# A change to a kernel

A Trainium2 kernel in Tile for eight cores. Each change is traced through the code before it is run; then its result is given, and at the end why.

## The inputs

From the reference program:

~~~python
D_MODEL = 1024
BATCH = 1
SEQ = 1024
DEPTH = 1
PLE_DIM = 256
D_CONF = D_MODEL // 2
D_SC = D_MODEL // 2
N_GROUPS_CONF = 8
N_GROUPS_SC = 8
CONF_KERNEL = 31
SC_KERNEL = 3
FFN_KERNEL = 3
D_FF = 2816
EPS = 1e-6
W_IN_COLS = 2 * D_CONF + 3 * D_SC + 2 * D_MODEL
GRID_W = 64
CTX_LEN = 256
D_MIX = D_MODEL
D_ATTN = D_MIX // 2
D_POOL = D_MIX - D_ATTN
MLA_HEADS = 4
QK_NOPE_DIM = 128
QK_ROPE_DIM = 64
QK_HEAD_DIM = QK_NOPE_DIM + QK_ROPE_DIM
V_HEAD_DIM = D_ATTN // MLA_HEADS
Q_LORA_RANK = 256
KV_LORA_RANK = 128
ROPE_AXIS_DIM = QK_ROPE_DIM // 2
ROPE_BASE = 10000.0
POOL_WINDOWS = (2, 4, 8, 16)
POOL_GROUPS = len(POOL_WINDOWS)
POOL_GROUP_DIM = D_POOL // POOL_GROUPS
Q_BLOCK = 128
NORM_EPS = 1e-6
OFF_CQ = 0
OFF_CKV = OFF_CQ + Q_LORA_RANK
OFF_KR = OFF_CKV + KV_LORA_RANK
OFF_GA = OFF_KR + QK_ROPE_DIM
OFF_PIN = OFF_GA + D_ATTN
OFF_GP = OFF_PIN + D_POOL
D_IN_PROJ = OFF_GP + D_POOL
_drawn_inputs = setup_float32
def setup_float32(seed=0):
    out = dict(first_inputs(seed))
    for name, value in second_inputs(seed + 1).items():
        if name != "x":
            out[name + "_2"] = value
    return out
def setup_float32(seed=0):
    import zlib
    import numpy as np
    out = dict(_drawn_inputs(seed))
    spreads = {}
    factors = {'b_gate': 8.0,
     'conv_a_b': 4.79,
     'ln_a_g': 3.21,
     'ln_a_b': 8.0,
     'conv_f_b': 6.214,
     'g_ple': 7.987,
     'ctx_2': 8.0,
     'c_ctx_2': 8.0,
     'b_mod_2': 5.488,
     'norm_g_2': 3.107,
     'q_lora_g_2': 8.0,
     'w_uq_2': 4.478,
     'kv_lora_g_2': 8.0,
     'q_norm_g_2': 8.0,
     'k_norm_g_2': 8.0,
     'pool_scale_2': 4.412}
    for name, (base, spread) in spreads.items():
        noise = np.random.default_rng([zlib.crc32(name.encode()), seed]).standard_normal(out[name].shape)
        drawn = base * np.exp(spread * noise) if base else spread * noise
        out[name] = __import__('jax').numpy.asarray(drawn.astype(out[name].dtype))
    for name, factor in factors.items():
        out[name] = (out[name] * factor).astype(out[name].dtype)
    return out
def setup_inputs():
    return {k: jnp.asarray(v).astype(jnp.bfloat16) for k, v in setup_float32(0).items()}
~~~

## The kernel

This version passes the check below. Parts that the changes do not touch are left out, as marked.

~~~python
import numpy as np
from concourse import mybir, bass
from concourse.replica_groups import PhysicalAddress, get_dma_mask_from_physical, logical_to_physical_core_id
BF = mybir.dt.bfloat16
FP = mybir.dt.float32
HF = mybir.dt.float16
I32 = mybir.dt.int32
ACT = mybir.ActivationFunctionType
OP = mybir.AluOpType
AX = mybir.AxisListType
EPS = 1e-6
ALL8 = ("core_a", "core_b", "hbm")
GROUPS = [list(range(8))]
FS = 352
def input_shard_spec():
    return {
        "p": (None, None, ALL8, None),
        "ctx_2": (None, ALL8, None),
        "w_mod_2": (None, None, ALL8),
        "w_down": (None, ALL8, None),
        "conv_f_w": (None, None, ALL8),
        "conv_f_b": (None, ALL8),
    }
# ... lines 24 to 46 left out
def _rot():
    m = np.zeros((128, 128), np.float16)
    for b in (0, 64):
        for h in (0, 32):
            for i in range(16):
                m[b + h + 16 + i, b + h + i] = -1.0
                m[b + h + i, b + h + 16 + i] = 1.0
    return m
def kernel(tc, ins, outs):
    nc = tc.nc
    pid = nc.partition_id()
    tab_d = nc.inline_tensor(_tables(), name="tables")
    rot_d = nc.inline_tensor(_rot(), name="rotm")
    with tc.sbuf_pool(name="sb", bufs=1) as sb, tc.sbuf_pool(name="wp", bufs=11) as wp:
        _body(tc, nc, pid, tab_d, rot_d, sb, wp, ins, outs)
def _body(tc, nc, pid, tab_d, rot_d, sb, wp, ins, outs):
    V, S, G, T = nc.vector, nc.scalar, nc.gpsimd, nc.tensor
    cur = {"p": sb}
    E = mybir.EngineType
    order = tc.manual_schedule(engines={E.Activation, E.Pool, E.SP, E.PE})
    order.__enter__()
    def st(shape, dt, name):
        return cur["p"].tile(shape, dt, name=name)
    def bcast(ap, n):
        return ap.unsqueeze(2).to_broadcast([ap.shape[0], ap.shape[1], n])
    def midb(ap, k):
        return ap.unsqueeze(1).to_broadcast([ap.shape[0], k, ap.shape[1]])
    def kview(ap, cols):
        return ap.rearrange("(k p) n -> p k n", p=128)[:, :, cols]
    W = {}
    def preload(name):
        S.preload_act_table_set(name)
    TANH, LNEXP, GELU = "exp_and_others", "natural_log_exp_and_others", "gelu_apprx_tanh_and_others"
    t = wp.tile([128, 4096], BF, name="w_in512", tag="w")
    W["in512"] = t[:].rearrange("p (k n) -> p k n", k=8)
    S.dma_start(out=W["in512"][:, 0:4, :], in_=kview(ins["w_in"][0], slice(512, 1024))[:, 0:4, :])
# ... lines 83 to 91 left out
    G.affine_select(out=ident[:], in_=ones[:], pattern=[[1, 128]], compare_op=OP.is_equal, fill=0.0, base=0,
                    channel_multiplier=-1)
# ... lines 94 to 101 left out
    def onesc(v, name):
        t = st([128, 128], BF, name)
        V.memset(t[:], v)
        return t
# ... lines 106 to 112 left out
    def wload(key, src, k, n):
        t = wp.tile([128, 4096], BF, name="w_" + key, tag="w")
        v = t[:, 0 : k * n].rearrange("p (k n) -> p k n", k=k)
        nc.sync.dma_start(out=v, in_=src)
        W[key] = v
    rows = {t: 0 for t in "ABCD"}
    def vec(t, key, ap):
        n = ap.shape[0]
        r = rows[t]
        nc.sync.dma_start(out=pvs_[t][r : r + n, 0 : ap.shape[1]], in_=ap)
        col[key] = (t, r)
        rows[t] = r + n
        assert rows[t] <= 128, rows
    def vrow(t, key, ap):
        vec(t, key, ap.rearrange("(r c) -> r c", c=128))
    def flatw(key):
        return ins[key][0].rearrange("k (t c) -> (k t) c", c=128)
# ... lines 130 to 132 left out
    tab = st([128, 1025], FP, "tab")
# ... lines 134 to 146 left out
    def win(c0):
        wload("in%d" % c0, kview(w_in, slice(c0, c0 + 512)), 8, 512)
# ... lines 149 to 188 left out
    mod_w = wp.tile([128, 4096], BF, name="mod_w", tag="w")[:, 0:3072].rearrange("p (k n) -> p k n", k=8)
# ... lines 190 to 193 left out
    for i in range(2):
        t = wp.tile([128, 4096], BF, name="w_up%d" % i, tag="w")
        W["up%d" % i] = t[:, 0 : 8 * FS].rearrange("p (k h n) -> p k h n", k=4, h=2)
    def load_up(i):
        for h in range(2):
            nc.sync.dma_start(out=W["up%d" % i][:, :, h, :], in_=w_up[:, 4 * i : 4 * i + 4, h, bass.ds(pid * FS, FS)])
# ... lines 200 to 202 left out
    PS = None
    ring = {"mm": 0, "st": 0}
    def bankv(b):
        return PS[:, 512 * b : 512 * b + 512]
    def pt(n, w, dt=FP, b=None):
        if PS is None:
            t = psp.tile([128, 512], FP, name="mm", tag="mm")[:]
        else:
            if b is None:
                b = ring["mm"] % 6
                ring["mm"] += 1
            t = bankv(b)
        v = t if dt == FP else t.bitcast(dt)
        return v[:, 0 : n * w].rearrange("p (n w) -> p n w", n=n)
    def stat(w, n=1, b=None):
        if PS is None:
            t = pss.tile([128, 512], FP, name="st", tag="st")[:]
        else:
            if b is None:
                b = 6 + ring["st"] % 2
                ring["st"] += 1
            t = bankv(b)
        return t[:, 0:w] if n == 1 else t[:, 0 : n * w].rearrange("p (n w) -> p n w", n=n)
    def mm(out, pairs):
        n = len(pairs)
        for i, (a, b) in enumerate(pairs):
            T.matmul(out, a, b, start=(i == 0), stop=(i == n - 1))
    def zmm(key, mt, out, rhs, K=8):
        w = W[key]
        mm(out, [(w[:, k, mt * 128 : mt * 128 + 128], rhs(k)) for k in range(K)])
    def rsqrt(out, in_, eps, scale=None):
        rws, n = out.shape[0], out.shape[1]
        v, y2 = (sb.tile([128, 130], FP, name="nt%d" % i, tag="nt%d" % i, bufs=2)[0:rws, 0:n] for i in range(2))
        if scale is None:
            V.tensor_scalar(v, in_, eps, None, OP.add)
        else:
            V.tensor_scalar(v, in_, scale, eps, OP.mult, OP.add)
        V.tensor_scalar(y2.bitcast(I32), v.bitcast(I32), 1, None, OP.logical_shift_right)
        V.tensor_scalar(out.bitcast(I32), y2.bitcast(I32), -1.0, 1597463007.0, OP.mult, OP.add)
# ... lines 242 to 245 left out
    def lnexp(out, in_, bias):
        sh = list(out.shape)
        t = sb.tile([128, 512], FP, name="lnt", tag="lnt", bufs=2)[0 : sh[0], 0 : int(np.prod(sh[1:]))]
        if len(sh) == 3:
            t = t.rearrange("p (a b) -> p a b", a=sh[1])
        S.activation(t, in_, ACT.Ln, bias=bias)
        S.activation(out, t, ACT.Exp, scale=-0.5)
    pvT = {t: sb.tile([128, 128], FP, name="pvT" + t) for t in "ABCD"}
    def pv_ready(t):
        ps = pt(1, 128, BF)[:, 0, :]
        T.transpose(ps, pvs_[t][:], ident[:])
        V.tensor_copy(pvT[t][:], ps)
    def pcol(key, i=0, n=1):
        t, r = col[key]
        return pvT[t][:, r + i : r + i + n]
    ssx = st([128, 2], FP, "ssx")
    V.memset(ssx[:], 1.0)
# ... lines 263 to 266 left out
    lx = st([128, 2], FP, "lx")
    S.activation(lx[:], ssx[:], ACT.Ln, scale=1.0 / 1024, bias=epsc[:, 0:1])
    S.activation(rx[:], lx[:], ACT.Exp, scale=-0.5)
    preload(TANH)
    dm = st([128, 128], HF, "dm")
    V.tensor_scalar(dm[:], ident16[:], rx[:, 0:1], None, OP.mult)
    dh = st([32, 32], HF, "dh")
    V.tensor_scalar(dh[:], ident16[0:32, 0:32], rx[0:32, 1:2], tab[0:32, 0:1], OP.mult, OP.mult)
    hT = st([128, 8, 160], HF, "hT")
    xT = st([128, 8, 128], BF, "xT")
    pv_ready("A")
    for g in range(4):
        ps = pt(2, 160)
# ... lines 280 to 283 left out
        if g == 3:
            for i in range(2):
                S.activation(hT[:, 6 + i, :], ps[:, i, :], ACT.Copy, scale=pcol("g_mix", 6 + i))
        else:
            V.tensor_tensor(hT[:, 2 * g : 2 * g + 2, :], ps, bcast(pcol("g_mix", 2 * g, 2), 160), OP.mult)
    pv_ready("B")
    big0 = sb.tile([128, 16384], BF, name="big0", tag="big")
    da = big0[:, 0 : 31 * 512].rearrange("p (t c w) -> p t c w", t=31, c=4)
    for ct in range(3):
        G.affine_select(out=da[:, :, ct, :], in_=bcast(pvT["B"][:, ct : ct + 121 : 4], 128),
                        pattern=[[0, 31], [1, 128]], compare_op=OP.is_equal, fill=0.0, base=0, channel_multiplier=-1)
    db = st([128, 12, 128], BF, "db")
    G.affine_select(out=db[:], in_=bcast(pcol("conv_b_w", 0, 12), 128), pattern=[[0, 12], [1, 128]],
                    compare_op=OP.is_equal, fill=0.0, base=0, channel_multiplier=-1)
# ... lines 298 to 300 left out
    lng_h = sb.tile([128, 8], FP, name="lng_h")
# ... lines 302 to 305 left out
    for g in range(2):
        ps = pt(2, 158)
        for i in range(2):
            zmm("in512", 2 * g + i, ps[:, i, :], lambda k: hT[:, k, 2:160])
        S.activation(tg[:, 2 * g : 2 * g + 2, :], ps, ACT.Tanh, scale=0.5)
    for g in range(2):
        ps = pt(2, 158)
        for i in range(2):
            zmm("in0", 2 * g + i, ps[:, i, :], lambda k: hT[:, k, 2:160])
        V.scalar_tensor_tensor(a[:, 2 * g : 2 * g + 2, :], tg[:, 2 * g : 2 * g + 2, :], 1.0, ps, OP.add, OP.mult)
    ps = pt(8, 128, BF)
    for k in range(8):
        T.transpose(ps[:, k, :], x_main[:, k * 128 : k * 128 + 128], ident[:])
    S.copy(xT[:], ps)
    scc = st([128, 4, 130], HF, "scc")
    cv = st([128, 4, 130], HF, "cv")
    scb = st([128, 4, 128], HF, "scb")
    for g in range(2):
        ps = pt(2, 130)
        for i in range(2):
            zmm("in1536", 2 * g + i, ps[:, i, :], lambda k: hT[:, k, 30:160])
        S.copy(scc[:, 2 * g : 2 * g + 2, :], ps)
    c = st([128, 4, 128], FP, "c")
    c16 = st([128, 4, 128], HF, "c16")
    def conva(ct0, n):
        ps = pt(n, 128)
        for i in range(n):
            ct = ct0 + i
            r = col["conv_a_b"][1] + ct
            for k in range(31):
                T.matmul(ps[:, i, :], da[:, k, ct, :], a[:, ct, k : k + 128], start=(i == 0 and k == 0), stop=False)
            T.matmul(ps[:, i, :], pvs_["D"][:], ident2[:, r : r + 1].to_broadcast([128, 128]), start=False, stop=(i == n - 1))
        S.activation(c[:, ct0 : ct0 + n, :], ps, ACT.Copy, scale=0.5)
        S.copy(c16[:, ct0 : ct0 + n, :], c[:, ct0 : ct0 + n, :])
    for k in range(31):
        for ct, e in ((3, V),):
# ... lines 342 to 347 left out
    for g in range(2):
        ps = pt(2, 130)
        for i in range(2):
            zmm("in2048", 2 * g + i, ps[:, i, :], lambda k: hT[:, k, 30:160])
        V.tensor_tensor(cv[:, 2 * g : 2 * g + 2, :], scc[:, 2 * g : 2 * g + 2, :], ps, OP.mult)
    conva(2, 1)
    S.copy(c16[:, 3:4, :], c[:, 3:4, :])
    ps = pt(4, 128)
    for i in range(4):
        zmm("in1024", i, ps[:, i, :], lambda k: hT[:, k, 32:160])
    S.copy(scb[:], ps)
    s16 = st([128, 4, 128], BF, "s16")
    ps = pt(4, 128)
    for ct in range(4):
        mm(ps[:, ct, :], [(db[:, k * 4 + ct, :], cv[:, ct, k : k + 128]) for k in range(3)])
    V.tensor_tensor(s16[:], scb[:], ps, OP.mult)
    tga = st([128, 8, 128], HF, "tga")
    tgb = st([128, 8, 128], HF, "tgb")
    def gates(off, half, dst):
        ps = pt(4, 128)
        w = W["in%d" % (2560 + off + 512 * half)]
        for mt in range(4):
            r = col["b_gate"][1] + off // 128 + half * 4 + mt
            for k in range(8):
                T.matmul(ps[:, mt, :], w[:, k, mt * 128 : mt * 128 + 128], hT[:, k, 32:160],
                         start=(mt == 0 and k == 0), stop=False)
            T.matmul(ps[:, mt, :], pvs_["D"][:], ident[:, r : r + 1].to_broadcast([128, 128]), start=False, stop=(mt == 3))
        S.activation(dst[:, 4 * half : 4 * half + 4, :], ps, ACT.Tanh, scale=0.5)
    cur["p"] = sb
    ct_ = st([128, 16], FP, "ct_")
# ... lines 378 to 385 left out
    mean = stat(128)
    mm(mean, [(o512[:], c16[:, k, :]) for k in range(4)])
    V.tensor_tensor(c[:], c[:], midb(mean, 4), OP.subtract)
    sq = st([128, 4, 128], BF, "sq")
    S.activation(sq[:], c[:], ACT.Square)
    gates(0, 0, tga)
    var = stat(128)
    mm(var, [(o512[:], sq[:, k, :]) for k in range(4)])
    rs = st([128, 128], FP, "rs_ln")
    rsqrt(rs[:], var, EPS)
    V.tensor_tensor(c[:], c[:], midb(rs[:], 4), OP.mult)
    gates(1024, 0, tgb)
    ta = st([128, 4, 128], HF, "ta")
    as16 = st([128, 4, 128], HF, "as16")
    for ct in range(4):
        S.activation(ta[:, ct, :], c[:, ct, :], ACT.Tanh, scale=lng_h[:, ct : ct + 1], bias=lng_h[:, 4 + ct : 5 + ct])
        V.tensor_scalar(c[:, ct, :], c[:, ct, :], pcol("ln_a_g", ct), pcol("ln_a_b", ct), OP.mult, OP.add)
    V.scalar_tensor_tensor(as16[:], ta[:], 1.0, c[:], OP.add, OP.mult)
    gates(0, 1, tga)
    pv_ready("C")
    cc = pcol("c_2", 0, 16)
    S.activation(ct_[:], cc, ACT.Tanh, scale=0.5)
    V.scalar_tensor_tensor(ct_[:], ct_[:], 1.0, cc, OP.add, OP.mult)
    V.tensor_scalar(cs[:].rearrange("p k j -> p j k"), ct_[:].rearrange("p (j k) -> p j k", j=2), 0.5, None, OP.mult)
# ... lines 410 to 416 left out
    for g in range(2):
        es = slice(4 * g, 4 * g + 4)
        pb = pt(4, 128)
        for i in range(4):
            zmm("bout", 4 * g + i, pb[:, i, :], lambda k: s16[:, k, :], K=4)
        V.scalar_tensor_tensor(m2[:, es, :], tgb[:, es, :], 1.0, pb, OP.add, OP.mult)
    ps = pt(3, 2)
    for m in range(3):
        mm(ps[:, m, :], [(mod_w[:, k, m * 128 : m * 128 + 128], cs[:, k, :]) for k in range(8)])
    V.tensor_copy(modl[:].rearrange("p (m j) -> p m j", j=2), ps)
    for g in range(2):
        es = slice(4 * g, 4 * g + 4)
        pa = pt(4, 128)
        for i in range(4):
            zmm("aout", 4 * g + i, pa[:, i, :], lambda k: as16[:, k, :], K=4)
        V.scalar_tensor_tensor(m1[:, es, :], tga[:, es, :], 1.0, pa, OP.add, OP.mult)
        V.scalar_tensor_tensor(m16[:, es, :], m1[:, es, :], 0.5, m2[:, es, :], OP.mult, OP.add)
    preload(LNEXP)
    cur["p"] = sb
    ps = pt(8, 32)
# ... lines 437 to 442 left out
    x1 = sb.tile([128, 8, 128], FP, name="x1", tag="x13")
# ... lines 444 to 447 left out
    big1 = sb.tile([128, 2, 2, 8, 512], HF, name="big1", tag="big")
# ... lines 449 to 451 left out
    with tc.collective(replica_groups=GROUPS, shared_outs=[h2g, rsg[:], modg[:]], sems=6) as cx:
        inc3 = cx.remote_dma_broadcast_einops(modg[:], modl[:], remote_sem=cx.sems[5], repeat="R p f -> S p R f")
        wops = {}
        def wo(q, k0, k1):
            if k0 == 0:
                wops[q] = pt(2, 128)
            w = W["wo%d" % (q // 2)]
            for k in range(k0, k1):
                for i in range(2):
                    mt = 2 * (q % 2) + i
                    T.matmul(wops[q][:, i, :], w[:, k, mt * 128 : mt * 128 + 128], m16[:, k, :],
                             start=(k == 0 and i == 0), stop=(k == 7 and i == 1))
        for q in range(4):
            es = slice(2 * q, 2 * q + 2)
            if q == 0:
                wo(0, 0, 4)
# ... lines 468 to 472 left out
            ps = wops[q]
            V.scalar_tensor_tensor(x1[:, es, :], ps, 0.5, xT[:, es, :], OP.mult, OP.add)
            V.tensor_tensor(h2[:, es, :], x1[:, es, :], bcast(pcol("g_ffn", 2 * q, 2), 128), OP.mult)
            if q == 0:
                V.tensor_copy(W["up1"][:, 0, :, 0], h2[:, 0, 0:2])
                load_up(1)
            S.activation(sqt[:, es, :], x1[:, es, :], ACT.Square)
            for k in range(2 * q, 2 * q + 2):
                T.matmul(ss, o1024[:], sqt[:, k, :], start=(k == 0), stop=(k == 7))
            inc = cx.remote_dma_broadcast_einops(h2g[:, q], h2[:, es, :].rearrange("p k w -> p (k w)"),
                                                 remote_sem=cx.sems[q], repeat="R p f -> S p R f")
        lnexp(rs2[:], ss, epsc[:, 0:1])
# ... lines 485 to 495 left out
    dn = wp.tile([128, 4096], BF, name="w_dn", tag="w")[:, 0:3072].rearrange("p (k n) -> p k n", k=3)
# ... lines 497 to 500 left out
    for i in range(2):
        wload("out%d" % i, kview(ins["w_out_2"][0], slice(512 * i, 512 * i + 512)), 8, 512)
    wload("ple", ins["w_ple"][0].rearrange("(k p) n -> p k n", p=128), 2, 1024)
    nc.sync.dma_start(out=tab[:, 1:], in_=tv[bass.ds(pid, 1), :, 1:].rearrange("a p f -> (a p) f"))
    for i in range(2):
        wload("pg%d" % i, kview(ins["w_ple_gate"][0], slice(512 * i, 512 * i + 512)), 8, 512)
    w2 = ins["w_in_2"][0]
    t = wp.tile([128, 4096], BF, name="w2a", tag="w")
    wq = t[:].rearrange("p (k n) -> p k n", k=8)
    nc.sync.dma_start(out=wq[:, :, 0:448], in_=kview(w2, slice(0, 448)))
    nc.sync.dma_start(out=wq[:, :, 448:512], in_=kview(w2, slice(384, 448)))
    wload("pin", kview(w2, slice(960, 1472)), 8, 512)
    t = wp.tile([128, 4096], BF, name="wsm", tag="w")
    wuq = t[:, 0:1536].rearrange("p (k n) -> p k n", k=2)
    wukv = t[:, 1536:2560]
    wpool = t[:, 2560:3072].rearrange("p (g n) -> p g n", g=4)
    rotm = t[:, 3072:3200].bitcast(HF)
    nc.sync.dma_start(out=wuq, in_=ins["w_uq_2"][0].rearrange("(k p) n -> p k n", p=128))
    nc.sync.dma_start(out=wukv, in_=ins["w_ukv_2"][0])
    nc.sync.dma_start(out=wpool, in_=ins["w_pool_2"][0].rearrange("g p n -> p g n"))
    nc.sync.dma_start(out=rotm, in_=rot_d[:, :])
    cur["p"] = sb
    mod = sb.tile([128, 24, 2], FP, name="mod")
    scg = sb.tile([128, 8, 2], FP, name="scg")
    hh = st([128, 8, 128], HF, "hh")
    hhc = st([128, 8, 33], HF, "hhc")
    cbs = st([128, 68], FP, "cbs")
# ... lines 528 to 541 left out
    MW = (128, 128, 96)
    def up_mm(ps, mt, h, c, ks):
        w = MW[mt]
        for k in ks:
            T.matmul(ps[0:w, :], W["up%d" % (k // 4)][:, k % 4, h, 128 * mt : 128 * mt + w],
                     h2g[:, k // 2, 4 * c : 4 * c + 4, (k % 2) * 128 : (k % 2) * 128 + 128],
                     start=(k == 0), stop=(k == 7))
    def cfw(k, mt):
        return pcol("cfw%d" % k, mt) if mt < 2 else pcol("cfwt", k)
    def gate_copy(pg, pv, mt, c):
        w = MW[mt]
        o = 512 * c
        V.tensor_tensor(gs[0:w, mt, 2 + o : 514 + o], pg[0:w, :], rsg[0:w, o : o + 512], OP.mult)
        vc = s2.tile([128, 512], HF, name="vc", tag="vc", bufs=2)
        vs = s2.tile([128, 512], HF, name="vs", tag="vs", bufs=4)
        S.copy(vc[0:w, :], pv[0:w, :])
        G.tensor_tensor(vs[0:w, :], vc[0:w, :], rsg[0:w, o : o + 512], OP.mult)
        return vs
    def gate_conv(mt, c):
        w = MW[mt]
        o = 512 * c
        fg = s2.tile([128, 512], FP, name="fg", tag="fg", bufs=2)
        ge = s2.tile([128, 512], HF, name="ge", tag="ge", bufs=2)
        b = pcol("cfb", mt) if mt < 2 else pcol("cfb2")
        S.activation(fg[0:w, :], gs[0:w, mt, o : o + 512], ACT.Identity, scale=cfw(0, mt)[0:w], bias=b[0:w])
        for k in (1, 2):
            V.scalar_tensor_tensor(fg[0:w, :], gs[0:w, mt, o + k : o + k + 512], cfw(k, mt)[0:w], fg[0:w, :],
                                   OP.mult, OP.add)
        S.activation(ge[0:w, :], fg[0:w, :], ACT.Gelu_apprx_tanh)
        return ge
    def gate_mul(ge, vs, mt, c):
        w = MW[mt]
        o = 512 * c
        V.tensor_tensor(ff[0:w, mt, o : o + 512], ge[0:w, :], vs[0:w, :], OP.mult)
    def bank():
        return pt(1, 512)[:, 0, :]
    def modulation():
        V.tensor_tensor(mod[:], modg[:].rearrange("p r (m j) -> p (r m) j", j=2), bcast(pcol("bmod", 0, 24), 2), OP.add)
# ... lines 580 to 588 left out
        for g in range(2):
            ps = stat(128, 4)
            for i in range(4):
                dg = s2.tile([128, 128], HF, name="dg", tag="dg", bufs=8)
                V.tensor_scalar(dg[:], ident16[:], mod[:, 16 + 4 * g + i, 0:1], None, OP.mult)
                mm(ps[:, i, :], [(ones[:], dg[:])])
            S.copy(gB[:, 512 * g : 512 * g + 512], ps.rearrange("p n w -> p (n w)"))
    order.__exit__(None, None, None)
    order = tc.manual_schedule(engines={E.Activation, E.Pool, E.PE, E.DVE, E.SP})
# ... lines 598 to 608 left out
        for h, ps in enumerate((pg, pv)):
# ... lines 610 to 617 left out
    def fold(e, ks):
        for g in range(2):
            for k in ks:
                e.tensor_tensor(wog[g][:, k, :], W["out%d" % g][:, k, :], gB[:, 512 * g : 512 * g + 512], OP.mult)
    fold(G, range(6))
    PC = ((0, 4), (4, 2), (6, 2))
    def piece(h, p):
        m0, n = PC[p]
        v = big1[:, h].rearrange("p a r f -> p (a r f)")[:, 1024 * m0 : 1024 * (m0 + n)]
        return v.rearrange("p (r f) -> p r f", r=8)
    part = [piece(0, p) for p in range(3)]
    red = [piece(1, p) for p in range(3)]
    with tc.collective(replica_groups=GROUPS, shared_outs=red, sems=3) as cx:
        for p, c in ((0, 0), (1, 0), (0, 1), (1, 1), (2, 0), (2, 1)):
            m0, n = PC[p]
            for i in range(n):
# ... lines 634 to 641 left out
                if i % 2 == 0:
                    S.copy(dst, src)
                else:
                    V.tensor_copy(dst, src)
# ... lines 646 to 650 left out
    def warm(n):
        ps = pt(1, 512)[:, 0, :]
        for _ in range(n):
            T.matmul(ps, ident[:], W["pin"][:, 0, :], start=True, stop=True)
    cur["p"] = sb
    pvs = s2.tile([128, 8, 128], HF, name="pvs")
    pT = s2.tile([128, 2, 128], BF, name="pT")
    x2 = s2.tile([128, 8, 128], FP, name="x2")
    x2p = s2.tile([128, 8, 128], FP, name="x2p")
    tp = ff[:].rearrange("p a b -> p (a b)").bitcast(FP)[:, 0:1024].rearrange("p (a b) -> p a b", a=8)
    th = h2
    def ple():
        ps = pt(2, 128, BF)
        for k in range(2):
            T.transpose(ps[:, k, :], pr[:, k * 128 : k * 128 + 128], ident[:])
        S.copy(pT[:], ps)
        for g in range(2):
            ps = pt(4, 128)
            for i in range(4):
                zmm("ple", 4 * g + i, ps[:, i, :], lambda k: pT[:, k, :], K=2)
            S.activation(pvs[:, 4 * g : 4 * g + 4, :], ps, ACT.Copy, scale=0.5)
    ple()
    preload(LNEXP)
    ss = stat(128)
    pgb = [pt(4, 128), pt(4, 128)]
    def pg(b, k0, k1):
        for k in range(k0, k1):
            for i in range(4):
                T.matmul(pgb[b][:, i, :], W["pg%d" % b][:, k, 128 * i : 128 * i + 128], xg[:, k, :],
                         start=(k == 4 and i == 0), stop=(k == 7 and i == 3))
    def x2_piece(p):
        m0, n = PC[p]
        es = slice(m0, m0 + n)
        if p == 0:
            src = [rt0[:, r_, :] for r_ in range(4)]
        else:
            src = [red[p][:, r_, :] for r_ in range(8)]
        ps = pt(n, 128)
        mm(ps.rearrange("p n w -> p (n w)"), [(ident16[:], r_) for r_ in src])
        V.tensor_tensor(x2[:, es, :], ps, x1[:, es, :], OP.add)
        V.tensor_tensor(xg[:, es, :], x2[:, es, :], bcast(pcol("g_ple", m0, n), 128), OP.mult)
        S.activation(sqt[:, es, :], x2[:, es, :], ACT.Square)
        G.tensor_tensor(x2p[:, es, :], x2[:, es, :], pvs[:, es, :], OP.add)
    gsv = gs[:].rearrange("p a b -> p (a b)").bitcast(HF)
    rt0 = gsv[:, 0:2048].rearrange("p (a b) -> p a b", a=4)
# ... lines 696 to 705 left out
    for key, c0 in (("ga", 448), ("gp", 1472)):
        t = wp.tile([128, 4096], BF, name="w_" + key, tag="w")
        V.tensor_copy(t[:, 0:1], part[2][:, 7, 128:129])
        W[key] = t[:].rearrange("p (k n) -> p k n", k=8)
        nc.sync.dma_start(out=W[key], in_=kview(w2, slice(c0, c0 + 512)))
    x2_piece(2)
    pg(0, 0, 4)
# ... lines 713 to 717 left out
    pg(1, 6, 8)
    wqt = lambda k, i: wq[:, k, 128 * i : 128 * i + 128]
    ce = pt(1, 68)[:, 0, :]
    for i in range(2):
        mm(ce[:, 33 * i : 33 * i + 33], [(wqt(k, 2 + i), hhc[:, k, :]) for k in range(8)])
    for i in range(2):
        mm(ce[:, 66 + i : 67 + i], [(wqt(k, i), hhc[:, k, 32:33]) for k in range(8)])
    lnexp(rsf[:], ss, epsc[:, 0:1])
    preload(TANH)
    x3 = sb.tile([128, 8, 128], FP, name="x3", tag="x13")
    for g in range(2):
        es = slice(4 * g, 4 * g + 4)
        V.tensor_tensor(tp[:, es, :], pgb[g], midb(rsf[:], 4), OP.mult)
        S.activation(th[:, es, :], tp[:, es, :], ACT.Tanh, scale=0.5)
    preload(LNEXP)
    V.tensor_copy(cbs[:], ce)
# ... lines 734 to 736 left out
    for g in range(2):
        es = slice(4 * g, 4 * g + 4)
        V.tensor_tensor(th[:, es, :], th[:, es, :], pvs[:, es, :], OP.mult)
        V.tensor_tensor(x3[:, es, :], x2p[:, es, :], th[:, es, :], OP.add)
        if g == 0:
            G.tensor_tensor(sqt[:, es, :], x3[:, es, :], x3[:, es, :], OP.mult)
        else:
            S.activation(sqt[:, es, :], x3[:, es, :], ACT.Square)
        V.tensor_tensor(xg[:, es, :], x3[:, es, :], bcast(gfs[:, es], 128), OP.mult)
    ssg.__exit__(None, None, None)
    psg.__exit__(None, None, None)
    psg = tc.psum_pool(name="pa", bufs=1)
    PS = psg.__enter__().tile([128, 4096], FP, name="psum")
# ... lines 750 to 752 left out
    def latents(k0, k1):
        for b, ps in ((1, kkps), (0, cqps)):
            for k in range(k0, k1):
                for i in range(2):
                    T.matmul(ps[:, i, :], wqt(k, 2 * b + i), xg[:, k, :], start=(k == 0 and i == 0),
                             stop=(k == 7 and i == 1))
# ... lines 759 to 776 left out
    GB = [st([128, 480], HF, "GB%d" % g) for g in range(2)]
    big2 = sb.tile([128, 16384], HF, name="big2", tag="big")
    def cut(o, *dims):
        v = big2[:, o : o + int(np.prod(dims))]
        return v if len(dims) == 1 else v.rearrange("p (a b) -> p a b", a=dims[0])
    ed = st([128, 64], HF, "ed")
    KVp = [cut(3840 * g, 8, 480) for g in range(2)]
    KVc = cut(7680, 8, 160)
    def zpin(i):
        zmm("pin", i, upin[:, i, :], lambda k: hh[:, k, :])
    def hhx(g):
        es = slice(4 * g, 4 * g + 4)
        G.tensor_tensor(hh[:, es, :], xg[:, es, :], midb(rsf[:], 4), OP.mult)
        G.tensor_tensor(hh[:, es, :], hh[:, es, :], bcast(mod[:, es, 0], 128), OP.add)
    V.tensor_tensor(kk0[:, :, 0:128], kkps, midb(rsf[:], 2), OP.mult)
    V.tensor_tensor(cq2[:], cqps, midb(rsf[:], 2), OP.mult)
    for k in range(2):
        V.tensor_scalar(cqa[:, :, 16 * k : 16 * k + 16], cq2[:, k, :].rearrange("p (s i) -> p s i", s=8),
# ... lines 795 to 797 left out
    SB_, GA_ = 6, 7
    ss = stat(160, b=SB_)
    mm(ss, [(o128[:], sq_ckv[:])])
    warm(2)
    rckv = st([128, 160], FP, "rckv")
# ... lines 803 to 807 left out
    V.tensor_scalar(ckb[:], kk0[:, 0, :], cbs[:, 32:33], pcol("kv_lora_g_2"), OP.add, OP.mult)
    ps_rot = pt(1, 128)[:, 0, :]
    mm(ps_rot, [(rotm, kr16[:, 0:128])])
    krt = st([128, 128], FP, "krt")
    V.tensor_tensor(krt[:], kr16[:, 0:128], tab[:, 1:129], OP.mult)
    V.tensor_tensor(ckv[:], ckb[:], rckv[:], OP.mult)
    krr = st([128, 160], FP, "krr")
    V.tensor_tensor(krr[:, 0:128], ps_rot, tab[:, 129:257], OP.mult)
    V.tensor_copy(krr[:, 128:160], kr16[:, 128:160])
    V.tensor_tensor(krr[:, 0:128], krr[:, 0:128], krt[:], OP.add)
# ... lines 818 to 820 left out
    for g in range(2):
        ps = pt(2, 160)
        for i in range(2):
            h = 2 * g + i
            mm(ps[:, i, :], [(wukv[:, 256 * h : 256 * h + 128], ckv[:])])
        kps.append(ps)
        S.activation(ksq[:, 2 * g : 2 * g + 2, :], ps, ACT.Square)
    rk = [st([128, 2, 160], FP, "rk%d" % g) for g in range(2)]
    def kstat(g):
        ss = stat(160, 2, b=SB_)
        T.matmul(ss, ohalf[:], midb(krs[:], 2), start=True, stop=False)
        T.matmul(ss, ones[:], ksq[:, 2 * g : 2 * g + 2, :], start=False, stop=True)
        lnexp(rk[g][:], ss, epsc[:, 2:3])
    def kout(g):
        V.scalar_tensor_tensor(GB[g][:].rearrange("p (h w) -> p h w", h=3)[:, 0:3:2, :], kps[g], gk2[:, 0:1], rk[g][:],
                               OP.mult, OP.mult)
        for j in range(2):
            sl = slice(64 * j, 64 * j + 64)
            V.tensor_tensor(GB[g][sl, 160:320], krr[sl, :], rk[g][sl, j, :], OP.mult)
    ga_ps = pt(4, 128, b=GA_)
    def zga(k0, k1):
        for k in range(k0, k1):
            for i in range(4):
                T.matmul(ga_ps[:, i, :], W["ga"][:, k, 128 * i : 128 * i + 128], hh[:, k, :],
                         start=(k == 0 and i == 0), stop=(k == 7 and i == 3))
    qn_ps = pt(4, 128)
    qr_ps = pt(2, 128)
    with tc.collective(replica_groups=GROUPS, shared_outs=[rcv[:], KVp[0], KVp[1], KVc], sems=5) as cx:
        def send(i, dst, src, **kw):
            return cx.remote_dma_broadcast_einops(dst, src, remote_sem=cx.sems[i], **(kw or dict(repeat="R p f -> S p R f")))
        hhx(0)
        i0 = send(0, rcv[:], cqa[:], rearrange="R p S f -> S p R f")
        i5 = send(4, KVc, ckv[:])
        cx.wait_inc(cx.sems[4], i5, acquire=[KVc])
        hhx(1)
        cx.wait_inc(cx.sems[0], i0, acquire=[rcv[:]])
        cqv = [rcv[:, :, 16 * k : 16 * k + 16].rearrange("p n i -> p i n") for k in range(2)]
        sqc = st([128, 2, 128], BF, "sqc")
        for k in range(2):
            S.activation(sqc[:, k, :].rearrange("p (i n) -> p i n", n=8), cqv[k], ACT.Square)
        zga(0, 1)
        sqs = st([128, 128], BF, "sqs")
        V.tensor_tensor(sqs[:], sqc[:, 0, :], sqc[:, 1, :], OP.add)
        kstat(0)
        for h in range(4):
            mm(qn_ps[:, h, :].rearrange("p (i n) -> p i n", n=8),
               [(wuqg[:, k, 192 * h : 192 * h + 128], cqv[k]) for k in range(2)])
        for g in range(2):
            mm(qr_ps[:, g, :].rearrange("p (i n) -> p i n", n=8),
               [(wuqr[k][:, 128 * g : 128 * g + 128], cqv[k]) for k in range(2)])
        qr16 = st([128, 256], HF, "qr16")
        V.tensor_scalar(qr16[:].rearrange("p (n w) -> p n w", n=2), qr_ps, pcol("gq2"), None, OP.mult)
        kout(0)
        i1 = send(1, KVp[0][:, :, 0:320], GB[0][:, 0:320])
        i1 = send(2, KVp[0][:, :, 320:480], GB[0][:, 320:480])
        qsq = st([128, 6, 128], BF, "qsq")
        S.activation(qsq[:, 0:4, :], qn_ps, ACT.Square)
        S.activation(qsq[:, 4:6, :], qr_ps, ACT.Square)
        qrt = st([128, 2, 128], FP, "qrt")
        qro = st([128, 2, 128], FP, "qro")
        V.tensor_tensor(qrt[:], qr16[:].rearrange("p (n w) -> p n w", n=2), midb(tab[:, 257:385], 2), OP.mult)
        ckc = st([128, 8, 32], HF, "ckc")
        V.tensor_copy(ckc[:], KVc[:, :, 128:160])
        kstat(1)
        kout(1)
        i1 = send(3, KVp[1], GB[1][:])
        ss = stat(128, 4, b=4)
        T.matmul(ss, oce[:], midb(sqs[:], 4), start=True, stop=False)
        zga(1, 3)
        T.matmul(ss.rearrange("p n w -> p (n w)"), ones[:], qsq[:, 0:4, :].rearrange("p n w -> p (n w)"), start=False, stop=False)
        for h in range(4):
            T.matmul(ss[:, h, :], omask[:, h % 2, :], qsq[:, 4 + h // 2, :], start=False, stop=(h == 3))
        rq = st([128, 4, 128], FP, "rq")
        lnexp(rq[:], ss, epsc[:, 3:4])
        ps_rot = pt(2, 128, b=SB_)
        mm(ps_rot.rearrange("p n w -> p (n w)"), [(rotm, qr16[:])])
        cT = st([128, 10, 128], HF, "cT")
        cT_ps = [pt(5, 128, HF, b=b) for b in (5, 0)]
        for g in range(2):
            for i in range(5):
                t = 5 * g + i
                src = KVc[:, t, 0:128] if t < 8 else ckc[:, 4 * (t - 8) : 4 * (t - 8) + 4, :].rearrange("p r w -> p (r w)")
                T.transpose(cT_ps[g][:, i, :], src, ident16[:])
        zga(3, 8)
        ss1 = stat(128, b=4)
        mm(ss1, [(o1024[:], sqt[:, k, :]) for k in range(8)])
        l3 = st([128, 128], FP, "l3")
        S.copy(cT[:, 0:5, :], cT_ps[0])
        S.copy(cT[:, 5:10, :], cT_ps[1])
        S.activation(l3[:], ss1, ACT.Ln, bias=epsc[:, 0:1])
        S.activation(rs3[:], l3[:], ACT.Exp, scale=-0.5)
        preload(TANH)
        qn = st([128, 4, 128], HF, "qn")
        V.scalar_tensor_tensor(qn[:], qn_ps, pcol("gq"), rq[:], OP.mult, OP.mult)
        V.tensor_tensor(qro[:], ps_rot, midb(tab[:, 385:513], 2), OP.mult)
        V.tensor_tensor(qro[:], qro[:], qrt[:], OP.add)
        for j in range(2):
            sl = slice(64 * j, 64 * j + 64)
            V.tensor_tensor(qrr[sl, j:4:2, :], qro[sl], rq[sl, j:4:2, :], OP.mult)
        cx.wait_inc(cx.sems[1], i1, acquire=[KVp[0][:, :, 0:320]])
        cx.wait_inc(cx.sems[2], i1, acquire=[KVp[0][:, :, 320:480]])
        cx.wait_inc(cx.sems[3], i1, acquire=[KVp[1]])
    sga = st([128, 4, 128], FP, "sga")
    sgp = st([128, 4, 128], FP, "sgp")
    x4 = h2
    G.tensor_tensor(xg[:], x3[:], bcast(pcol("g_final", 0, 8), 128), OP.mult)
    G.tensor_tensor(x4[:], xg[:], midb(rs3[:], 8), OP.mult)
    br = st([128, 8, 128], HF, "br")
    U = st([128, 4, 144], FP, "U")
    edv = ed[:].rearrange("p (g e) -> p g e", g=4)
    pl16 = st([128, 4, 128], HF, "pl16")
    def pool_branch():
        eL = edg[:, bass.ds(pid, 1), :].rearrange("p a (g e) -> p (a g) e", g=4)
        eR = edg[:, bass.ds(pid + 2, 1), :].rearrange("p a (g e) -> p (a g) e", g=4)
        G.tensor_copy(U[:, :, 0:8], eL[:, :, 8:16])
        G.tensor_copy(U[:, :, 136:144], eR[:, :, 0:8])
        S1, S2, S3, S4 = (st([128, n, 144], FP, "S%d" % n) for n in (4, 3, 2, 1))
        G.tensor_tensor(S1[:, :, 0:143], U[:, :, 0:143], U[:, :, 1:144], OP.add)
        G.tensor_tensor(S2[:, :, 0:141], S1[:, 1:4, 0:141], S1[:, 1:4, 2:143], OP.add)
        G.tensor_tensor(S3[:, :, 0:137], S2[:, 1:3, 0:137], S2[:, 1:3, 4:141], OP.add)
        G.tensor_tensor(S4[:, :, 0:129], S3[:, 1:2, 0:129], S3[:, 1:2, 8:137], OP.add)
        pl = st([128, 4, 128], FP, "pl")
        rc = tab[:, 513:1025].rearrange("p (g w) -> p g w", g=4)
        for g, Sk in enumerate((S1, S2, S3, S4)):
            o = 8 - (1 << g)
            G.tensor_tensor(pl[:, g, :], Sk[:, 0, o : o + 128], rc[:, g, :], OP.mult)
        G.tensor_tensor(pl16[:], pl[:], U[:, :, 8:136], OP.subtract)
    pshalf = st([128, 4], FP, "pshalf")
    V.tensor_scalar(pshalf[:], pcol("pool_scale_2", 0, 4), 0.5, None, OP.mult)
    yr = xg[:].rearrange("p a b -> p (a b)").bitcast(BF)
    fin = [cut(2048 * i, 8, 256).bitcast(BF) for i in range(4)]
    qring = [SB_]
    def qtile():
        b = qring[0]
        qring[0] = 13 - b
        return bankv(b)
    sring = [0]
    def stile():
        b = sring[0] % 2
        sring[0] += 1
        return PS[:, 1536 * b : 1536 * b + 1536]
    if True:
        Sx = {}
        def scores(h):
            s = Sx[h] = stile()
            kv = KVp[h // 2]
            o = 320 * (h % 2)
            for (c0, n) in ((0, 512), (512, 512), (1024, 256)):
                r = c0 // 128
                if n == 512:
                    kn_, kr_ = kv[:, r : r + 4, o : o + 128], kv[:, r : r + 4, 160:288]
                else:
                    kn_, kr_ = kv[:, :, o + 128 : o + 160], kv[:, :, 288:320]
                mm(s[:, c0 : c0 + n], [(qn[:, h, :], kn_), (qrr[:, h, :], kr_)])
        P, sm, mx = {}, {}, {}
        PT0 = st([128, 10, 128], HF, "PT0")[:]
        def rowmax(h):
            mx[h] = s3.tile([128, 1], FP, name="mx", tag="mx", bufs=3)
            V.tensor_reduce(mx[h][:], Sx[h][:, 0:1280], AX.X, OP.max, negate=True)
        def expo(h):
            P[h] = cut(11008 + 1280 * (h % 3), 1280)
            sm[h] = s3.tile([128, 1], FP, name="sm", tag="sm", bufs=3)
            S.activation(P[h], Sx[h][:, 0:1280], ACT.Exp, bias=mx[h][:], accum_out=sm[h][:])
        def norm(h):
            V.reciprocal(sm[h][:], sm[h][:])
            V.tensor_scalar(P[h], P[h], sm[h][:], None, OP.mult)
        def transp(h):
            PT = cut(14848, 10, 128) if h % 2 else PT0
            for g in range(2):
                pq = qtile()
                pv_ = pq.bitcast(HF)[:, 0:640].rearrange("p (n w) -> p n w", n=5)
                for i in range(5):
                    t = 5 * g + i
                    T.transpose(pv_[:, i, :], P[h][:, t * 128 : t * 128 + 128], ident16[:])
                if g == 0:
                    V.tensor_copy(PT[:, 0:5, :], pv_)
                else:
                    S.copy(PT[:, 5:10, :], pv_)
            return PT
        def outmm(ks, first, last):
            for g in range(2):
                o = fo[:, 512 * g : 512 * g + 512]
                for n, k in enumerate(ks):
                    T.matmul(o, br[:, k, :], wog[g][:, k, :], start=(first and n == 0), stop=(last and n == len(ks) - 1))
                if first:
                    for i in range(4):
                        T.matmul(o[:, 128 * i : 128 * i + 128], x4[:, 4 * g + i, :], ident16[:], start=False, stop=False)
        def values1(h, PT):
            po = qtile()
            mm(po[:, 0:128], [(cT[:, t, :], PT[:, t, :]) for t in range(10)])
            ol = s3.tile([128, 128], HF, name="ol", tag="ol", bufs=2)
            S.copy(ol[:], po[:, 0:128])
            return ol
        def values2(h, ol):
            po2 = qtile()
            mm(po2[:, 0:128], [(wukv[:, 256 * h + 128 : 256 * h + 256], ol[:])])
            V.scalar_tensor_tensor(br[:, h, :], po2[:, 0:128], 0.5, sga[:, h, :], OP.mult, OP.mult)
        def pool_out():
            ps = qtile().rearrange("p (n w) -> p n w", n=4)
            for g in range(4):
                mm(ps[:, g, :], [(wpool[:, g, :], pl16[:, g, :])])
            for g in range(4):
                V.scalar_tensor_tensor(br[:, 4 + g, :], ps[:, g, :], pshalf[:, g : g + 1], sgp[:, g, :], OP.mult, OP.mult)
        S.activation(sga[:], ga_ps, ACT.Tanh, scale=0.5)
        scores(0)
        rowmax(0)
        scores(1)
        expo(0)
        rowmax(1)
        V.scalar_tensor_tensor(sga[:], sga[:], 1.0, ga_ps, OP.add, OP.mult)
        upin = qtile().rearrange("p (n w) -> p n w", n=4)
        for i in range(4):
            zpin(i)
        norm(0)
        V.tensor_copy(edv[:, :, 0:8], upin[:, :, 0:8])
        V.tensor_copy(edv[:, :, 8:16], upin[:, :, 120:128])
        expo(1)
        V.tensor_copy(U[:, :, 8:136], upin)
        with tc.collective(replica_groups=GROUPS, shared_outs=[edg[:, 1:9, :]], sems=1) as cx:
            inc = cx.remote_dma_broadcast_einops(edg[:, 1:9, :], ed[:], remote_sem=cx.sems[0], repeat="R p f -> S p R f")
            cx.wait_inc(cx.sems[0], inc, acquire=[edg[:, 1:9, :]])
        pool_branch()
        scores(2)
        norm(1)
        PT_0 = transp(0)
        rowmax(2)
        scores(3)
        expo(2)
        PT_1 = transp(1)
        rowmax(3)
        ol0 = values1(0, PT_0)
        gp_ps = stile()[:, 0:512].rearrange("p (n w) -> p n w", n=4)
        for i in range(4):
            zmm("gp", i, gp_ps[:, i, :], lambda k: hh[:, k, :])
        norm(2)
        expo(3)
        values2(0, ol0)
        ol1 = values1(1, PT_1)
        S.activation(sgp[:], gp_ps, ACT.Tanh, scale=0.5)
        PT_2 = transp(2)
        norm(3)
        values2(1, ol1)
        V.scalar_tensor_tensor(sgp[:], sgp[:], 1.0, gp_ps, OP.add, OP.mult)
        PT_3 = transp(3)
        ol2 = values1(2, PT_2)
        fo = stile()
        outmm((0, 1), True, False)
        values2(2, ol2)
        ol3 = values1(3, PT_3)
        pool_out()
        outmm((2,), False, False)
        values2(3, ol3)
        outmm((4, 5, 6, 7, 3), False, True)
        for q in range(4):
            src, dst = fo[:, 256 * q : 256 * q + 256], yr[:, 256 * q : 256 * q + 256]
            if q % 2 == 0:
                V.tensor_copy(dst, src)
            else:
                S.copy(dst, src)
        with tc.collective(replica_groups=GROUPS, shared_outs=fin, sems=4) as cx:
            for arm in tc.SwitchCoreId([E.Pool]):
                me = arm.logical % 8
                phys = [logical_to_physical_core_id(arm.logical - me + r_, arm.node_id_4) for r_ in range(8)]
                to = PhysicalAddress.from_phys(phys[0])
                masks = [get_dma_mask_from_physical(p_, phys[0]) for p_ in phys]
                for q in range(4):
                    cx.remote_dma(fin[q][:, me], yr[:, 256 * q : 256 * q + 256], remote_sem=cx.sems[q], pid=to.pnc,
                                  routing_id=to.rid, dma_engine_mask=masks[me])
                if me == 0:
                    for q in range(4):
                        cx.wait_inc(cx.sems[q], sum(m_.bit_count() for m_ in masks), acquire=[fin[q]])
        for q in range(4):
            nc.sync.dma_start(out=outs[0][0].rearrange("(r p) n -> p r n", p=128)[:, :, 256 * q : 256 * q + 256],
                              in_=fin[q])
    s3g.__exit__(None, None, None)
    psg.__exit__(None, None, None)
    order.__exit__(None, None, None)
~~~

## The check

Each version is built for the chip and then run in the instruction-level simulator with its race detector on. The run must end, and the outputs must be finite and agree with the reference within bounds. A version can fail by a data race, a semaphore race, a deadlock, NaN or inf, wrong values, a read of memory that it has not written, or a refusal by the build. The simulator fills memory that was never written with NaN and refuses most reads of bytes that still belong to an earlier tile. Tile gives a tile its slot at its first write; tiles of one tag take their slots in the order in which the code first writes them, while other ready work may be reordered; a deadlock over slots is found when the kernel is built. The race detector takes semaphore waits and drains, with what follows from them, as order. Queue order serves between TensorE's matmuls and transposes, except in the row-tile case below; on another engine it does not order a compute instruction's write after an earlier compute instruction's read, whatever the distance. It also counts as data races, when nothing orders them, two engines on one PSUM bank and 32-partition quadrant, reads included; two matmuls from different row tiles of one tiling mode into one bank and quadrant; and two Pool instructions in which different Q7 cores both read or both write the same 16 partitions, the cores being counted from each operand's start partition. A wait on an engine's compute instruction covers its earlier compute instructions. Most reads of SBUF or PSUM bytes last written under another tensor's name are refused, padding included.

## Change 1, to the kernel above

~~~diff
--- before.py
+++ after.py
@@ -879,41 +879,44 @@
         qrt = st([128, 2, 128], FP, "qrt")
         qro = st([128, 2, 128], FP, "qro")
         V.tensor_tensor(qrt[:], qr16[:].rearrange("p (n w) -> p n w", n=2), midb(tab[:, 257:385], 2), OP.mult)
-        ckc = st([128, 8, 32], HF, "ckc")
-        V.tensor_copy(ckc[:], KVc[:, :, 128:160])
         kstat(1)
-        kout(1)
-        i1 = send(3, KVp[1], GB[1][:])
         ss = stat(128, 4, b=4)
         T.matmul(ss, oce[:], midb(sqs[:], 4), start=True, stop=False)
         zga(1, 3)
         T.matmul(ss.rearrange("p n w -> p (n w)"), ones[:], qsq[:, 0:4, :].rearrange("p n w -> p (n w)"), start=False, stop=False)
         for h in range(4):
             T.matmul(ss[:, h, :], omask[:, h % 2, :], qsq[:, 4 + h // 2, :], start=False, stop=(h == 3))
+        ps_rot = pt(2, 128, b=SB_)
+        mm(ps_rot.rearrange("p n w -> p (n w)"), [(rotm, qr16[:])])
+        V.tensor_tensor(qro[:], ps_rot, midb(tab[:, 385:513], 2), OP.mult)
+        V.tensor_tensor(qro[:], qro[:], qrt[:], OP.add)
+        ckc = st([128, 8, 32], HF, "ckc")
+        V.tensor_copy(ckc[:], KVc[:, :, 128:160])
+        kout(1)
+        i1 = send(3, KVp[1], GB[1][:])
         rq = st([128, 4, 128], FP, "rq")
         lnexp(rq[:], ss, epsc[:, 3:4])
-        ps_rot = pt(2, 128, b=SB_)
-        mm(ps_rot.rearrange("p n w -> p (n w)"), [(rotm, qr16[:])])
         cT = st([128, 10, 128], HF, "cT")
         cT_ps = [pt(5, 128, HF, b=b) for b in (5, 0)]
         for g in range(2):
+            if g == 1:
+                zga(3, 8)
             for i in range(5):
                 t = 5 * g + i
                 src = KVc[:, t, 0:128] if t < 8 else ckc[:, 4 * (t - 8) : 4 * (t - 8) + 4, :].rearrange("p r w -> p (r w)")
                 T.transpose(cT_ps[g][:, i, :], src, ident16[:])
-        zga(3, 8)
         ss1 = stat(128, b=4)
         mm(ss1, [(o1024[:], sqt[:, k, :]) for k in range(8)])
         l3 = st([128, 128], FP, "l3")
         S.copy(cT[:, 0:5, :], cT_ps[0])
+        gac = st([128, 4, 128], HF, "gac")
+        S.copy(gac[:], ga_ps)
         S.copy(cT[:, 5:10, :], cT_ps[1])
         S.activation(l3[:], ss1, ACT.Ln, bias=epsc[:, 0:1])
         S.activation(rs3[:], l3[:], ACT.Exp, scale=-0.5)
         preload(TANH)
         qn = st([128, 4, 128], HF, "qn")
         V.scalar_tensor_tensor(qn[:], qn_ps, pcol("gq"), rq[:], OP.mult, OP.mult)
-        V.tensor_tensor(qro[:], ps_rot, midb(tab[:, 385:513], 2), OP.mult)
-        V.tensor_tensor(qro[:], qro[:], qrt[:], OP.add)
         for j in range(2):
             sl = slice(64 * j, 64 * j + 64)
             V.tensor_tensor(qrr[sl, j:4:2, :], qro[sl], rq[sl, j:4:2, :], OP.mult)
@@ -1006,28 +1009,37 @@
                     for i in range(4):
                         T.matmul(o[:, 128 * i : 128 * i + 128], x4[:, 4 * g + i, :], ident16[:], start=False, stop=False)
         def values1(h, PT):
-            po = qtile()
-            mm(po[:, 0:128], [(cT[:, t, :], PT[:, t, :]) for t in range(10)])
+            po = PS[:, 2816:2944]
+            mm(po, [(cT[:, t, :], PT[:, t, :]) for t in range(10)])
             ol = s3.tile([128, 128], HF, name="ol", tag="ol", bufs=2)
-            S.copy(ol[:], po[:, 0:128])
+            S.copy(ol[:], po)
             return ol
         def values2(h, ol):
-            po2 = qtile()
-            mm(po2[:, 0:128], [(wukv[:, 256 * h + 128 : 256 * h + 256], ol[:])])
-            V.scalar_tensor_tensor(br[:, h, :], po2[:, 0:128], 0.5, sga[:, h, :], OP.mult, OP.mult)
+            po2 = PS[:, 2944:3072]
+            mm(po2, [(wukv[:, 256 * h + 128 : 256 * h + 256], ol[:])])
+            V.scalar_tensor_tensor(br[:, h, :], po2, 0.5, sga[:, h, :], OP.mult, OP.mult)
+        def gp(g):
+            ps = PS[:, 1280:1536].rearrange("p (n w) -> p n w", n=2)
+            for i in range(2):
+                zmm("gp", 2 * g + i, ps[:, i, :], lambda k: hh[:, k, :])
+            return ps
+        def gp_act(g, ps):
+            es = slice(2 * g, 2 * g + 2)
+            S.activation(sgp[:, es, :], ps, ACT.Tanh, scale=0.5)
+            V.scalar_tensor_tensor(sgp[:, es, :], sgp[:, es, :], 1.0, ps, OP.add, OP.mult)
         def pool_out():
             ps = qtile().rearrange("p (n w) -> p n w", n=4)
             for g in range(4):
                 mm(ps[:, g, :], [(wpool[:, g, :], pl16[:, g, :])])
             for g in range(4):
                 V.scalar_tensor_tensor(br[:, 4 + g, :], ps[:, g, :], pshalf[:, g : g + 1], sgp[:, g, :], OP.mult, OP.mult)
-        S.activation(sga[:], ga_ps, ACT.Tanh, scale=0.5)
+        S.activation(sga[:], gac[:], ACT.Tanh, scale=0.5)
+        G.scalar_tensor_tensor(sga[:], sga[:], 1.0, gac[:], OP.add, OP.mult)
         scores(0)
         rowmax(0)
         scores(1)
         expo(0)
         rowmax(1)
-        V.scalar_tensor_tensor(sga[:], sga[:], 1.0, ga_ps, OP.add, OP.mult)
         upin = qtile().rearrange("p (n w) -> p n w", n=4)
         for i in range(4):
             zpin(i)
@@ -1043,25 +1055,24 @@
         scores(2)
         norm(1)
         PT_0 = transp(0)
+        scores(3)
         rowmax(2)
-        scores(3)
+        PT_1 = transp(1)
         expo(2)
-        PT_1 = transp(1)
         rowmax(3)
         ol0 = values1(0, PT_0)
-        gp_ps = stile()[:, 0:512].rearrange("p (n w) -> p n w", n=4)
-        for i in range(4):
-            zmm("gp", i, gp_ps[:, i, :], lambda k: hh[:, k, :])
+        g0 = gp(0)
+        ol1 = values1(1, PT_1)
+        gp_act(0, g0)
         norm(2)
         expo(3)
         values2(0, ol0)
-        ol1 = values1(1, PT_1)
-        S.activation(sgp[:], gp_ps, ACT.Tanh, scale=0.5)
         PT_2 = transp(2)
+        g1 = gp(1)
+        values2(1, ol1)
         norm(3)
-        values2(1, ol1)
-        V.scalar_tensor_tensor(sgp[:], sgp[:], 1.0, gp_ps, OP.add, OP.mult)
         PT_3 = transp(3)
+        gp_act(1, g1)
         ol2 = values1(2, PT_2)
         fo = stile()
         outmm((0, 1), True, False)
~~~

### Trace

1. The hunks in order.
   - Collective block: `ckc`, `kout(1)` and `send(3)` move down. `ps_rot` (bank 6) and the two `qro` lines move up.
   - `zga(3, 8)` (bank 7) goes between the two halves of the `cT` transposes (banks 5 and 0).
   - New tile `gac`, [128,4,128] HF, is copied on ACT from `ga_ps`.
   - `values1` and `values2` leave the `qtile` ring for `PS[:, 2816:2944]` and `PS[:, 2944:3072]`.
   - `gp`/`gp_act` compute the pool gate in two halves at `PS[:, 1280:1536]`.
   - `sga` is now built from `gac`, with its multiply on Pool.
   - The main sequence is reordered: `scores(3)` before `rowmax(2)`, `transp(1)` before `expo(2)`, `values1(1)` and the `gp` pieces earlier. `stile` is called once less.

2. Bank 6 in the moved block. `kstat(1)` writes `stat(160, 2, b=SB_)`, and `lnexp(rk[1]...)` reads it on ACT. `ps_rot` then overwrites bank 6, and DVE reads it in `qro`. Is `ps_rot` ordered after the ACT read? All of these are slices of the one tile `PS`, and Tile derives the waits from overlaps on it; DVE's read depends on PE's write. `qrt` is written before `qro` adds it, and `qr16` is written earlier too. The next user of bank 6 is `upin`, later still.

3. `kout(1)` reads `kps[1]`, `rk[1]` and `krr` later than before. Between its old and new places PE writes banks 4 (`ss`), 7 (`zga(1,3)`) and 6 (`ps_rot`). The `ss` and `zga` writes preceded other pending reads in the old order as well; a PE write landing on `kps[1]`'s bank would lose the data. The bank of `kps[1]` comes from the ring `% 6`, so it cannot be 6 or 7. Could it be 4? `kstat(1)` produces `rk[1]` and `ss` on bank 4 used to come after `kout(1)`. `kps`, `qn_ps` and `qr_ps` are four consecutive `pt` calls with two `pt` calls before them in print (`ps_rot` and an omitted stretch), so the exact ring position depends on left-out lines. Counting what can be counted: `kkps` and `cqps` also come from omitted lines. The ring tiles concerned are two `kps`, `qn_ps` and `qr_ps`, four consecutive ring banks. `qn_ps` must survive `ss` on 4 and `cT_ps` on 5 and 0, since `qn` reads `qn_ps` after all three. `qsq` reads `qr_ps` before `ss`. So `qn_ps` is in 1, 2 or 3, and `kps[1]`, the bank just before it, is in 0, 1 or 2. Bank 4 is excluded, and the bank-0 transposes still follow `kout(1)`.

4. `ckc` and `send(3)`. `ckc` reads `KVc`, acquired by the wait on `cx.sems[4]`, and is written before the transposes with t = 8, 9. `send(3)` still follows `kout(1)`, and `i1` is still the last send before the three `wait_inc` lines. No semaphore count changes.

5. `zga(3, 8)` between the transposes. A 2-byte transpose clears the bits of its own bank, 5 or 0, while the open `ga_ps` group sits in bank 7. The Trainium skill's PSUM page gives the zero region as one bank on the written quadrants, so the sum for k = 0..7 stays intact. `S.copy(gac[:], ga_ps)` comes after the k = 7 matmul in the code and depends on it.

6. `gac` and the Pool line. `G.scalar_tensor_tensor(sga[:], sga[:], 1.0, gac[:], OP.add, OP.mult)` has three SBUF operands starting at partition 0, so the bar on Pool touching PSUM is met; reading `ga_ps` directly would have broken it. Every core stays on its own 16 partitions. ACT writes `gac`, then `sga`; Pool depends on both, and `values2` on DVE waits for Pool. The result is (tanh+1)·z as before, with z rounded to fp16. Whether Pool takes this opcode is the remaining question: the printed code uses it only on V, and the Trainium skill does not say for this op. Pool runs software kernels for elementwise work, and nothing printed speaks against it. `gac` adds 1 KiB per partition; the total cannot be formed.

7. `stile` calls: scores 0..3 take tiles 0, 1, 0, 1, and `fo` takes tile 0, `PS[:, 0:1536]`, of which 0:1024 is used: banks 0 and 1. Does `fo` meet live data? `rowmax(2)` and `expo(2)` have read tile 0, and `gp` sits in bank 2. The long accumulation in banks 0 and 1 sees no other `start=True`: the later matmuls go to bank 5 and to banks 6/7.

8. Bank 5 now holds `scores(3)` columns 2560:2816, `po` at 2816:2944 and `po2` at 2944:3072. `values1(0)` and `values1(1)` run before `expo(3)`. Does their `start` destroy the scores? It clears bits, not data, and the score groups are closed, so the values stay for `expo(3)`. Collisions: PE `po` against DVE `rowmax(3)`, ACT `expo(3)` against PE, and DVE on `po2` against PE. Tile serializes same-bank pairs of two engines within a tensor, and `PS` is one tensor. Program order gives rowmax(3), po0, ol0 copy, po1, ol1 copy, expo(3), po2(0), DVE read, po2(1), DVE read, po(2). Each step waits only on earlier ones, so no cycle arises.

9. Bank 2: `gp(0)` comes after `rowmax(2)` and `expo(2)` in the code. ACT's Tanh reads it, then DVE reads it, ordered through `sgp`. `gp(1)` overwrites after `gp_act(0)`. `gp_act(1)` precedes `pool_out`. Slices 0:2 and 2:4 cover all four groups.

10. SBUF slots. `expo(3)` writes `P` slot 0, after `transp(0)` read it. `transp(2)` rewrites `PT0` after `values1(0)`; `transp(3)` rewrites `cut(14848)` after `values1(1)`. `ol` has two buffers: ol2 follows `values2(0)` and ol3 follows `values2(1)`. `mx` and `sm` have three: slot 0 is free after `expo(0)` and `norm(0)`.

11. `qtile` ring: upin 6, then each `transp` 7, 6, and `pool_out` 7. `upin` is read by its three copies before `transp(0)` reaches bank 6, and `ga_ps` in bank 7 was last read into `gac`. `scores(3)` placed before `rowmax(2)` needs tile 1 free, and `expo(1)` precedes it.

12. Weighing: no fault is found. The riskiest new access is `po`/`po2` sharing bank 5 with the live scores of head 3; the shared tile `PS`, with its same-bank serialization and bits-only clear, closes it. The Pool opcode and the 1 KiB of space leave a small doubt about the build. The forecast is a pass.

Verdict before the run: it passes the check (chance of passing: 83 in 100).

### Result

The version was refused by the build.

~~~text
ValueError: I-1923: Engine Pool is invalid for TensorScalarPtr instruction. Must be DVE. A scalar_tensor_tensor runs only on the Vector engine (DVE), and the compiler refuses the program. Use nc.vector.scalar_tensor_tensor
~~~

## Trying a fix

The build says that a `scalar_tensor_tensor`, lowered to TensorScalarPtr, is invalid on engine Pool and must be on DVE. The only printed line that issues one on Pool is the new `G.scalar_tensor_tensor(sga[:], sga[:], 1.0, gac[:], OP.add, OP.mult)`, which replaced a line on V. Operands and partitions play no part: the opcode is at fault. A repair has to form (tanh + 1)·z from `sga` and `gac` with instructions that Pool accepts. Calling V would build, but it would return the work to DVE, which the change relieved. The kernel already runs `G.tensor_tensor` with an FP and an HF input, as in `x2p`. So tanh·z into `sga`, then `gac` added, gives the same value on Pool. Every other printed `scalar_tensor_tensor` is on V.

~~~diff
--- before.py
+++ after.py
@@ -1035,5 +1035,6 @@
                 V.scalar_tensor_tensor(br[:, 4 + g, :], ps[:, g, :], pshalf[:, g : g + 1], sgp[:, g, :], OP.mult, OP.mult)
         S.activation(sga[:], gac[:], ACT.Tanh, scale=0.5)
-        G.scalar_tensor_tensor(sga[:], sga[:], 1.0, gac[:], OP.add, OP.mult)
+        G.tensor_tensor(sga[:], sga[:], gac[:], OP.mult)
+        G.tensor_tensor(sga[:], sga[:], gac[:], OP.add)
         scores(0)
         rowmax(0)
~~~

Both instructions use an opcode already run on Pool, read SBUF only and start at partition 0, so each Q7 core keeps its own partitions. Tile orders the second after the first, and `values2` after both. The product is rounded once before the addition, which is small beside fp16 `gac`. No tile is added. What remains is what the refusal hid: the 1 KiB of `gac` per partition and the new sharing of banks 2 and 5. A pass is likely. Chance of passing: 83 in 100.

The patched version was refused by the build.

~~~text
ValueError: Not enough space for pool "s3" with 43.40625 kb per partition, max_allocated=0 in MemoryType.SB. There was 42.90625 kb per partition left
Pool allocated at kernel.py:770
~~~

### A second try, on top of the first

The first fault is gone: the build no longer names Pool, and a shortage that the refusal hid now shows. Pool `s3` asks for 43.40625 KiB per partition and 42.90625 are left, 0.5 too many. The new tile `gac` holds 4·128 fp16 values, 1 KiB. Without it the demand would be 42.40625, if `cur["p"]` is then `s3`, as is likely. So `gac` sets the fault off, and a repair must free at least 0.5 KiB. `sgp`, 2 KiB of FP, stands unused until `gp_act(0)`, and both Pool instructions that read the copy come earlier in the code. Creating `sgp` before the copy and letting `gac` name it needs no further tile, and keeps the early release of bank 7 and the Pool work.

~~~diff
--- before.py
+++ after.py
@@ -910,5 +910,6 @@
         l3 = st([128, 128], FP, "l3")
         S.copy(cT[:, 0:5, :], cT_ps[0])
-        gac = st([128, 4, 128], HF, "gac")
+        sgp = st([128, 4, 128], FP, "sgp")
+        gac = sgp
         S.copy(gac[:], ga_ps)
         S.copy(cT[:, 5:10, :], cT_ps[1])
@@ -925,5 +926,4 @@
         cx.wait_inc(cx.sems[3], i1, acquire=[KVp[1]])
     sga = st([128, 4, 128], FP, "sga")
-    sgp = st([128, 4, 128], FP, "sgp")
     x4 = h2
     G.tensor_tensor(xg[:], x3[:], bcast(pcol("g_final", 0, 8), 128), OP.mult)
~~~

The demand falls by 1 KiB to 42.40625 against 42.90625 left, provided that `gac` was counted in `s3`. The staged gate now stays fp32. The new dependency is that ACT's Tanh in `gp_act(0)` overwrites `sgp` after Pool's two reads. Tile sees one tile and adds the wait, and those reads precede it in the code, so no cycle arises. The sharing of banks 2 and 5 is still unrun; the remaining risk is modest. Chance of passing: 85 in 100.

The patched version passed the check.

The run confirms that both build refusals are gone and that the patched version passes the check; it was not run on a chip. The first try's "Calling V would build" is wrong as it stands: the engine of that line does not change the room that `gac` takes, so with `gac` kept the refusal over space would have remained. The patches cure the faults and keep the multiply on Pool. They give up the separate fp16 copy, use two Pool instructions for one, and make ACT's Tanh in `gp_act(0)` wait for Pool's reads of `sgp`. That `gac` lay in `s3`, and so the 42.40625 figure, rests on left-out lines.

## Why change 1 failed

The deciding rule comes from the build's message: `scalar_tensor_tensor` has no Pool form. The parent was protected because its `sga` multiply ran on `V`, which may also read `ga_ps` in PSUM.

The second rule is space: a pool's tiles must fit into the SBUF left in each partition when it is allocated. The parent had no `gac`.

On a chip. The build refuses this version, so no program exists and nothing reaches a chip.

The trace in hindsight. Step 6 reached the deciding line and asked the right question, "Whether Pool takes this opcode is the remaining question". It then settled it with "nothing printed speaks against it", which closes a step on the absence of a rule. The code gave a signal, half of which step 6 itself noted: the printed `G.` compute calls of the parent are `affine_select`, `tensor_tensor` and `tensor_copy`, while each printed `scalar_tensor_tensor` is on `V`. The Trainium skill's "VectorE: DVE Perf Modes" page also names `scalar_tensor_tensor` among Vector instructions. That is a hint; the explicit rule comes from the message.

Step 6 also counted the 1 KiB of `gac` and said that the total cannot be formed from print, and the second refusal was over space. Step 12 gave the opcode and the space together only "a small doubt about the build", and both ended in a refusal.

Step 1 says that the `gp` pieces come earlier. In fact `gp(0)` keeps the old place right after `values1(0)`, and `gp(1)` moves later, behind `transp(2)`; step 9 works from the right order.

Step 3 is also loose. It calls `kps`, `qn_ps` and `qr_ps` "four consecutive `pt` calls with two `pt` calls before them in print", then says that the position depends on left-out lines. The two printed calls are the one inside `warm(2)` and `ps_rot`, and the `pt` for `ga_ps`, which stands between `kps` and `qn_ps`, has a fixed bank and does not move the ring. Its "0, 1 or 2" is an inference from the parent's passing. Neither slip bears on the two refusals.

To carry over. When a change moves an instruction from the Vector engine to Pool, check that Pool has that very instruction, as well as operands outside PSUM; `scalar_tensor_tensor` runs on the Vector engine only, while `tensor_tensor` runs on Pool. When it adds a tile to a nearly full pool, look for a tile that is not yet in use to hold the data.
